# A change to a kernel

A Trainium2 kernel in Tile. Each change is traced through the code before it is run; then its result is given, and at the end why.

## The inputs

From the reference program:

~~~python
D_MODEL = 1024
BATCH = 1
SEQ = 1024
DEPTH = 2
DEC_BATCH = 1
DEC_SEQ = 32
PAST_LEN = 256
CHUNK = 64
N_MIXERS = 2
N_SGU_LAYERS = (DEPTH + 1) // 2
N_POOL_LAYERS = DEPTH // 2
D_SGU = 2 * D_MODEL
SGU_GROUPS = 8
SGU_GROUP_DIM = D_SGU // SGU_GROUPS
SGU_LEN = 128
POOL_WINDOWS = (2, 4, 8, 16)
POOL_GROUPS = len(POOL_WINDOWS)
POOL_GROUP_DIM = D_MODEL // POOL_GROUPS
POOL_MAX_W = max(POOL_WINDOWS)
POOL_STATE = POOL_MAX_W - 1
D_FF = 4 * D_MODEL
N_MOD = 6
EPS = 1e-6
kernel_name = "hybrid_sgu_pool_stream_encoder_step"
_drawn_inputs = setup_inputs
def setup_inputs(seed: int = 0) -> dict:
    key = jax.random.key(seed)
    ks = jax.random.split(key, 20)
    f32 = jnp.float32
    nrm = lambda k, shape, s=1.0: (jax.random.normal(k, shape, f32) * s)
    return {
        "x_prompt": nrm(ks[0], (BATCH, SEQ, D_MODEL)),
        "x_sample": nrm(ks[1], (DEC_BATCH, DEC_SEQ, D_MODEL)),
        "cache_pool": nrm(ks[2], (N_POOL_LAYERS, DEC_BATCH, POOL_STATE, D_MODEL)),
        "c_prompt": nrm(ks[3], (BATCH, D_MODEL)),
        "c_sample": nrm(ks[4], (DEC_BATCH, D_MODEL)),
        "g_norm": 1.0 + nrm(ks[5], (DEPTH, 4, D_MODEL), 0.05),
        "w_ada": nrm(ks[6], (DEPTH, D_MODEL, N_MOD * D_MODEL), 0.5 * D_MODEL ** -0.5),
        "b_ada": nrm(ks[7], (DEPTH, N_MOD * D_MODEL), 0.02),
        "sgu_w_in": nrm(ks[8], (N_SGU_LAYERS, D_MODEL, 2 * D_SGU), D_MODEL ** -0.5),
        "sgu_g_v": 1.0 + nrm(ks[9], (N_SGU_LAYERS, D_SGU), 0.05),
        "sgu_w_s": nrm(ks[10], (N_SGU_LAYERS, SGU_GROUPS, SGU_LEN, SGU_LEN), SGU_LEN ** -0.5),
        "sgu_b_s": 1.0 + nrm(ks[11], (N_SGU_LAYERS, SGU_GROUPS, SGU_LEN), 0.1),
        "sgu_w_out": nrm(ks[12], (N_SGU_LAYERS, D_SGU, D_MODEL), D_SGU ** -0.5),
        "pool_w_grp": nrm(ks[13], (N_POOL_LAYERS, POOL_GROUPS, POOL_GROUP_DIM, POOL_GROUP_DIM), POOL_GROUP_DIM ** -0.5),
        "pool_scale": 1.0 + nrm(ks[14], (N_POOL_LAYERS, D_MODEL), 0.1),
        "ffn_w_up": nrm(ks[15], (DEPTH, D_MODEL, D_FF), D_MODEL ** -0.5),
        "ffn_w_down": nrm(ks[16], (DEPTH, D_FF, D_MODEL), D_FF ** -0.5),
    }
def setup_inputs(seed=0):
    import zlib
    import numpy as np
    out = dict(_drawn_inputs(seed))
    spreads = {}
    factors = {}
    for name, (base, spread) in spreads.items():
        noise = np.random.default_rng([zlib.crc32(name.encode()), seed]).standard_normal(out[name].shape)
        drawn = base * np.exp(spread * noise) if base else spread * noise
        out[name] = __import__('jax').numpy.asarray(drawn.astype(out[name].dtype))
    for name, factor in factors.items():
        out[name] = (out[name] * factor).astype(out[name].dtype)
    return out
~~~

## The kernel

This version passes the check below. Parts that the changes do not touch are left out, as marked.

~~~python
from collections import deque
from contextlib import ExitStack
import concourse.bass as bass
import concourse.tile as tile
from concourse import mybir
from concourse.masks import make_identity
from concourse._compat import with_exitstack
F32 = mybir.dt.float32
F32R = mybir.dt.float32r
AF = mybir.ActivationFunctionType
ALU = mybir.AluOpType
AX = mybir.AxisListType
P = 128
D = 1024
KB = D // P
SEQ = 1024
DEC = 32
SGU = 2048
FF = 4096
# ... lines 20 to 26 stand in the diff
WINDOWS = (2, 4, 8, 16)
@with_exitstack
def tile_stream_encoder_step(
    ctx: ExitStack,
# ... lines 31 to 53 left out
):
    nc = tc.nc
    act = nc.scalar.activation
    mm = nc.tensor.matmul
    time = {"pe": 0.0, "dve": 0.0}
    def tick(us):
        time["pe"] += us
        time["dve"] = max(time["dve"], time["pe"] - 4.0)
# ... lines 62 to 69 left out
    tt = on_dve(nc.vector.tensor_tensor, 0.16, 930.0)
    stt = on_dve(nc.vector.scalar_tensor_tensor, 0.16, 840.0)
    ts = on_dve(nc.vector.tensor_scalar, 0.1, 930.0)
    def pool(name, **kw):
        return ctx.enter_context(tc.tile_pool(name=name, bufs=1, reuse_waits="tile", **kw))
    const = pool("const")
    work = pool("work")
    psum = pool("psum", space=bass.MemoryType.PSUM)
    dram = pool("dram", space=bass.MemoryType.DRAM)
    ncol = [p + s for _, p, s in TILES]
    segs = [
        [(0, p, 0)] + ([(p, s, 1)] if s else []) for _, p, s in TILES
# ... lines 82 to 96 stand in the diff
    pick = const.tile([P, 36], F32, name="pick")
    nc.vector.memset(pick, 0.0)
    nc.vector.memset(pick[:, 3:4], 1.0)
    inv = const.tile([P, 16], F32, name="inv")
    epsT = const.tile([P, 1], F32, name="eps")
    nc.vector.memset(epsT, EPS * D / P)
    for i in range(16):
# ... lines 104 to 112 stand in the diff
        return psum.tile([P, 512], F32, tag="pd", bufs=3, name=name)
# ... lines 114 to 122 stand in the diff
        return work.tile(shape, F32, tag="x3", bufs=3, name=name)
    def t_raw(name):
        return work.tile([P, 1024], F32, tag="raw", bufs=RAW_SLOTS, name=name)
    rows = [
# ... lines 127 to 135 left out
    vec_rows = [t_m(f"row{i}") for i in range(3)]
    vecs = [
        const.tile([P, sum(k for _, k in parts)], F32, name=f"vec{i}")
        for i, parts in enumerate(rows)
    ]
    def load_vectors(i, part):
# ... lines 142 to 149 left out
    def turn_conditions():
# ... lines 151 to 154 left out
        pt = ps_ms("csilT")
# ... lines 156 to 158 left out
    def turn_vectors():
        for raw, v in zip(vec_rows, vecs):
            n = v.shape[1]
            pt = ps_ms("rowT")
# ... lines 163 to 170 left out
    ssx = const.tile([P, 9], F32, name="ssx")
# ... lines 172 to 223 left out
        gs, _ = mixes[n]
# ... lines 225 to 242 left out
        l, c, _ = passes[n]
# ... lines 244 to 258 left out
    every = list(range(NT))
# ... lines 260 to 265 left out
    passes += [(1, c, [NT - 1]) for c in (6, 7)]
    rest = []
    def some_ada(n):
        for _ in range(min(n, len(rest))):
            add, l, j = rest.pop(0)
            add(l, j)
    for b in range(3):
        add_x(b)
    for q in range(4):
        for j in (8 + 2 * q, 9 + 2 * q, 2 * q, 2 * q + 1):
# ... lines 276 to 285 stand in the diff
    some_ada(8)
    for p in range(2, 4):
        w_vpiece(p)
        some_ada(8)
# ... lines 290 to 296 left out
    for n, (l, c, tiles) in enumerate(passes):
# ... lines 298 to 300 left out
        elif len(tiles) > 1:
# ... lines 302 to 304 left out
    wpos = {k: i for i, k in enumerate(worder)}
    wdone = set()
    raws = {}
    loads = {}
    state = {"issued": 0, "next": 0, "raw": 0, "used": 0, "folds": 0}
    deferred = []
# ... lines 311 to 323 stand in the diff
            kind, key, ap, shape = stream[k]
            if in_raw(k):
                if state["raw"] == RAW_SLOTS:
                    return
                state["raw"] += 1
                r = t_raw(f"raw{k}")
            elif kind == "x":
                r = x_rows[key // 3][:, key % 3] if key < 8 else junk[:, :, P : 2 * P]
            else:
                r = work.tile([P, 1024], F32, tag="W", bufs=W_SLOTS, name=f"raw{k}")
            if kind == "x":
                nr = P if key < 8 else DEC
                i = (nc.scalar if key == 2 else nc.sync).dma_start(
                    r[:nr], ap.rearrange("t (k n) -> t k n", n=P)
# ... lines 338 to 343 left out
    def do_w(key, r):
        wh = work.tile([P, 1024], F32R, tag="W", bufs=W_SLOTS, name="wh_" + "_".join(map(str, key)))
        wl = work.tile([P, 1024], F32R, tag="W", bufs=W_SLOTS, name="wl_" + "_".join(map(str, key)))
# ... lines 347 to 354 left out
    def ada_finish(l, sl, view):
# ... lines 356 to 358 left out
        tt(out=m, in0=view, in1=b.unsqueeze(3).broadcast_to([P, nk // 2, 2, NV]), op=ALU.add)
        which, k0 = sl // 4, 2 * (sl % 4)
        slot = {1: (0, 0), 2: (1, 1), 4: (2, 2), 5: (3, 3)}.get(which)
        if slot is not None:
            cf, gi = slot
# ... lines 364 to 404 left out
    def do_ada(l, sl, q, r, w):
        nq = w // 128
        if q == 0:
            aas = [
                work.tile([P, 512], F32, tag="aa", bufs=2, name=f"aa{l}_{sl}_{w}_{i}")
# ... lines 410 to 461 left out
    def defer(step, us=None):
        at = 0.0 if us is None else max(time["pe"], time["dve"]) + us
        deferred.append((at, step))
    def run_deferred(force=False):
        n = len(deferred)
        while n > 0 and (force or deferred[0][0] <= time["pe"]):
            deferred.pop(0)[1]()
            n -= 1
    def x_squares(b, r):
        nr = P if b < 8 else DEC
        act(
# ... lines 473 to 483 stand in the diff
            for i in range(4):
                k = half * 4 + i
# ... lines 486 to 492 stand in the diff
            else:
                act(out=dst, in_=src, func=AF.Copy)
    x_turns = deque()
    def do_x(b, r):
# ... lines 497 to 499 left out
        else:
            x_turns.append(lambda: x_turn(b, r))
# ... lines 502 to 509 left out
    def stream_step():
        k = state["next"]
        kind, key, ap, shape = stream[k]
# ... lines 513 to 533 left out
    def stream_waits():
        kind, key = stream[state["next"]][:2]
# ... lines 536 to 539 left out
        return kind in ("ada", "wide") and time["dve"] > time["pe"] + 0.5
# ... lines 541 to 558 left out
    def pull(force=False):
# ... lines 560 to 570 left out
        try:
            step = next(f[1])
# ... lines 573 to 593 left out
    def spread(t, ss, tag, out, dg):
        npr, nsm = TILES[t][1], TILES[t][2]
        blk = [(c * P, P) for c in range(npr // P)] + ([(npr, nsm)] if nsm else [])
        nb = len(blk)
        ms, r0, q = t_st(f"ms_{tag}"), t_st(f"r0_{tag}"), t_st(f"q_{tag}")
        ts(ms[:, :nb], ss[:, :nb], 1.0 / D, EPS, op0=ALU.mult, op1=ALU.add)
        act(out=r0[:, :nb], in_=ms[:, :nb], func=AF.Sqrt)
        nc.vector.reciprocal(out=r0[:, :nb], in_=r0[:, :nb])
        tt(out=q[:, :nb], in0=r0[:, :nb], in1=r0[:, :nb], op=ALU.mult)
        stt(out=q[:, :nb], in0=q[:, :nb], scalar=-0.5, in1=ms[:, :nb], op0=ALU.mult, op1=ALU.mult)
        stt(out=r0[:, :nb], in0=q[:, :nb], scalar=1.5, in1=r0[:, :nb], op0=ALU.add, op1=ALU.mult)
        yield False
        pb = ps_ms(f"pb_{tag}")
        for b, (c0, w) in enumerate(blk):
            act(out=dg[:w, c0 : c0 + w], in_=ident[:w, :w], func=AF.Copy, scale=r0[:w, b : b + 1])
        for b, (c0, w) in enumerate(blk):
            mm(pb[:, c0 : c0 + w], ones[:w, :], dg[:w, c0 : c0 + w], start=True, stop=True)
        out.append(pb)
        yield False
    class Stat:
        def __init__(self, t, tag, split=True):
# ... lines 615 to 621 stand in the diff
                out=sq[:, k, :] if w == 1 else sq[:, k : k + 2, :],
                in_=A(self.t, k) if w == 1 else src,
                func=AF.Square,
            )
            if w == 1:
                for j in [k - 1] if k < 7 else [6, 7] if self.split else [6]:
                    if j == 1 and not self.split:
                        stt(
                            out=sq[:, 0, :],
                            in0=sq[:, 0, :],
                            scalar=epsT,
                            in1=sq[:, j, :],
                            op0=ALU.add,
                            op1=ALU.add,
                        )
                    elif j > 0:
                        tt(out=sq[:, 0, :], in0=sq[:, 0, :], in1=sq[:, j, :], op=ALU.add)
            else:
                for j in [k - 2] if k < 6 else [4, 6]:
                    if j > 0:
                        tt(out=sq[:, 0:2, :], in0=sq[:, 0:2, :], in1=sq[:, j : j + 2, :], op=ALU.add)
                if k == 6:
# ... lines 644 to 650 stand in the diff
                stt(
                    out=b,
                    in0=sq[:, 0, :],
                    scalar=epsT,
                    in1=a.bitcast(F32),
                    op0=ALU.add,
                    op1=ALU.subtract,
                )
        def finish(self, out):
            n = self.n
            yield 1.2
            pn = ps_ms(f"pn_{self.tag}")
            for i, x in enumerate(self.parts):
# ... lines 664 to 670 stand in the diff
            stt(out=q, in0=pn[:, :n], scalar=-0.5 / D, in1=q, op0=ALU.mult, op1=ALU.mult)
            stt(out=r, in0=q, scalar=1.5, in1=r, op0=ALU.add, op1=ALU.mult)
            out.append(r)
            yield False
    def residual(st, l, cf, tag, out, store=True, stat=True):
        t = st.t
        n = ncol[t]
        xos = {}
        def load(k2):
            xos[k2] = t_x(f"xo_{tag}_{k2}", [P, 2, n])
            nc.sync.dma_start(xos[k2], xd[t][:, 2 * k2 : 2 * k2 + 2, :])
        got = []
        yield from st.finish(got)
        r = got[0]
        st2 = Stat(t, tag + "x")
        for half in range(2):
            for k2 in (2 * half, 2 * half + 1):
                load(k2)
            for k2 in (2 * half, 2 * half + 1):
                for k in (2 * k2, 2 * k2 + 1):
                    for c0, w, v in segs[t]:
                        a = A(t, k, c0, w)
                        stt(
                            out=a,
                            in0=a,
                            scalar=coef[:, l, cf, v, k : k + 1],
                            in1=r[:, c0 : c0 + w],
                            op0=ALU.mult,
# ... lines 699 to 711 stand in the diff
        got = []
# ... lines 713 to 728 stand in the diff
                    scalar=coef[:, l, cf, v, k : k + 1],
                    in1=r[:, c0 : c0 + w],
                    op0=ALU.mult,
                    op1=ALU.mult,
                )
                xs.append(a)
            for a, (k, c0, w, v) in zip(xs, part):
                b = mod[:, l, sh * 8 + k, v : v + 1]
                act(out=hh[t][:, k, c0 : c0 + w], in_=a, func=AF.Identity, bias=b, scale=1.0)
            for a, (k, c0, w, v) in zip(xs, part):
                stt(
                    out=hl[t][:, k, c0 : c0 + w],
                    in0=a,
                    scalar=mod[:, l, sh * 8 + k, v : v + 1],
                    in1=hh[t][:, k, c0 : c0 + w].bitcast(F32),
                    op0=ALU.add,
                    op1=ALU.subtract,
                )
# ... lines 747 to 766 stand in the diff
        if b < 8:
            t, c0, m = min(b // 3, 2), (b - 3 * min(b // 3, 2)) * P, P
        else:
            t, c0, m = 2, 256, DEC
        for k in ks:
            wh, wl = need_w(("v", p, k // 2))
            o = (k % 2) * 512
            if b == 8:
                a = hs[k // 4][:, k % 4, :]
                tick(0.46)
                mm(ps[: 2 * m, :], a, wh[:, o : o + 512], start=k == 0, stop=False)
                mm(ps[: 2 * m, :], a, wl[:, o : o + 512], start=False, stop=k == KB - 1)
# ... lines 779 to 781 left out
            tick(0.69)
            a_h = hh[t][:, k, c0 : c0 + m]
            a_l = hl[t][:, k, c0 : c0 + m]
            mm(ps[:m, :], a_h, wh[:, o : o + 512], start=k == 0, stop=False)
# ... lines 786 to 801 left out
    def stream_to(kind, key):
        k = max(i for i, s in enumerate(stream) if s[0] == kind and s[1] == key)
        while state["next"] <= k:
            stream_step()
        run_deferred()
    early_ps = [(ps_dn if b < 3 else ps_up)(f"pv0_{b}") for b in range(5)]
    h0, h1, h2 = (first_norm(t) for t in range(NT))
    def early_mm(bs, q):
        wh, wl = witem[("v", 0, q)]
        for second in (False, True):
            for b in bs:
                t, c0 = b // 3, b % 3 * P
                tick(0.46 if second else 0.92)
                for k in range(2):
                    kb = 2 * q + k
# ... lines 817 to 833 left out
    with tc.manual_schedule():
        load_vectors(2, slice(0, 2))
        issue()
        load_vectors(2, slice(2, 4))
        load_vectors(0, slice(0, 1))
        load_vectors(1, slice(0, 1))
        turn_conditions()
        stream_to("x", 1)
        turn_vectors()
        stream_to("x", 2)
# ... lines 844 to 846 left out
        stream_to("w", ("v", 0, 0))
        pe_folds.pop(0)()
        for q in range(4):
            next(h0)
            if q == 0:
# ... lines 852 to 862 stand in the diff
            if q < 3:
                conditions(q + 1)
                stream_to("w", ("v", 0, q + 1))
                early_mm((3,), q)
                pe_folds.pop(0)()
                early_mm((4,), q)
                if q == 2:
# ... lines 870 to 876 stand in the diff
        ps = ps_ms("pv0_5")
        v_mm(ps, 0, 5, range(KB))
        next(h2)
        early_end((0,))
        stream_to("w", ("v", 1, 1))
        early_end((1, 2))
        stream_to("w", ("v", 1, 2))
        early_end((3,))
        stream_to("w", ("v", 1, 3))
        early_end((4,))
        statistics(h2)
        v_end(ps, 0, 5)
        for _ in h2:
# ... lines 890 to 901 stand in the diff
    def v_rms(t):
        c = slice(3 * t, 3 * t + 3)
        x, m, q = rv[:, c], rms[:, c, 0], rms[:, c, 1]
        nc.vector.tensor_reduce(out=x, in_=ssqv[:, c, :], op=ALU.add, axis=AX.X)
        ts(m, x, 1.0 / SGU, EPS, op0=ALU.mult, op1=ALU.add)
        act(out=x, in_=m, func=AF.Sqrt)
        nc.vector.reciprocal(out=x, in_=x)
        tt(out=q, in0=x, in1=x, op=ALU.mult)
        stt(out=q, in0=q, scalar=-0.5, in1=m, op0=ALU.mult, op1=ALU.mult)
        stt(out=x, in0=q, scalar=1.5, in1=x, op0=ALU.add, op1=ALU.mult)
    v_order = [(1, b) for b in range(6)] + [(p, b) for p in range(2) for b in range(6, 9)]
    v_order += [(p, b) for p in range(2, 4) for b in range(9)]
    time["dve"] = time["pe"] + 8.0
    for p, b in v_order:
        ps = ps_dn(f"pv{p}_{b}")
        v_mm(ps, p, b, range(KB))
# ... lines 918 to 924 stand in the diff
    def sgu_state():
        for q in range(4):
            vs = t_x(f"vst{q}", [P, 512])
            nc.sync.dma_start(vs[:DEC, :], vd[SEQ : SEQ + DEC, q * 512 : (q + 1) * 512])
            gb = t_x(f"gvb{q}", [P, 512])
            nc.sync.dma_start(
                gb[:DEC, :], sgu_g_v[0, q * 512 : (q + 1) * 512].partition_broadcast(DEC)
            )
            stt(
                out=vs[:DEC, :],
                in0=vs[:DEC, :],
                scalar=rv[:DEC, 8:9],
                in1=gb[:DEC, :],
                op0=ALU.mult,
                op1=ALU.mult,
            )
            nc.sync.dma_start(state_sgu_sample[0, 0, :, q * 512 : (q + 1) * 512], vs[:DEC, :])
            yield False
    fillers.append(("state", sgu_state()))
    fold_lag[0] = 0.3
    pending = []
# ... lines 946 to 966 stand in the diff
    sgu = sgu_stack.enter_context(tc.tile_pool(name="sgu", bufs=1, reuse_waits="tile"))
    def sgu_group(g):
        wt = sgu.tile([P, P], F32, tag="wt", bufs=2, name=f"wt{g}")
        nc.sync.dma_start(wt, sgu_w_s[0, g])
        bb = sgu.tile([P, P], F32, tag="bs", bufs=2, name=f"bs{g}")
        nc.scalar.dma_start(bb, sgu_b_s[0, g].partition_broadcast(P))
        def turn():
            pt = ps_ms(f"wsT{g}")
            nc.tensor.transpose(pt[:, :P], wt, ident)
            nc.vector.tensor_copy(wt, pt[:, :P])
            nc.vector.memset(wt[64:P, 0:64], 0.0)
        return wt, bb, [turn]
    def sgu_item(p, t, mix, after):
        gs, tiles = mixes[p]
        last = t == tiles[-1]
        n = ncol[t]
        col0, npr, nsm = TILES[t]
        nch = npr // P
        hid = []
        vls, wrs = {}, {}
        def inputs(g):
            vl = vls[g] = t_x(f"vl{g}_{t}", [P, 3, 256])
            nc.sync.dma_start(
                vl[:, :nch, :],
# ... lines 991 to 999 stand in the diff
                turn.pop()()
            wr = wrs[g] = t_m(f"wr{g}_{t}")
            for c in range(nch):
                b = col0 // P + c
                ts(wr[:, c * P : (c + 1) * P], wt, rv[:, b : b + 1], None, op0=ALU.mult)
            if nsm:
                ts(wr[:nsm, npr : npr + nsm], wt[:nsm, :nsm], rv[:nsm, 8:9], None, op0=ALU.mult)
        us = []
        def up(g, k):
# ... lines 1009 to 1021 stand in the diff
            sps = []
            tick(0.48 * nch + 0.2)
            for k in range(2):
                sp = ps_dn(f"psp{g}_{t}_{k}")
                sps.append(sp)
                for c in range(nch):
                    mm(
                        sp[:, c * P : (c + 1) * P],
                        vl[:, c, k * P : (k + 1) * P],
                        wr[:, c * P : (c + 1) * P],
                        start=True,
                        stop=True,
                    )
# ... lines 1035 to 1050 stand in the diff
                    op0=ALU.mult,
                    op1=ALU.add,
# ... lines 1053 to 1069 stand in the diff
                terms = []
# ... lines 1071 to 1078 stand in the diff
                if after is not None:
                    st.square(d)
                if last and d % 4 == 3:
                    for g in gs:
# ... lines 1083 to 1086 left out
        for j in range(4):
            up(gs[j // 2], j % 2)
# ... lines 1089 to 1093 left out
        pending.append(down)
    def ffn_item(p, t, after):
        l, c, tiles = passes[p]
        last = t == tiles[-1]
        n = ncol[t]
# ... lines 1099 to 1113 stand in the diff
                wh, wl = need_w(("dn", p, d // 2))
                terms = []
# ... lines 1116 to 1123 stand in the diff
                if after is not None:
                    st.square(d)
                    if l == 1 and t == NT - 1:
                        scale_last(d)
# ... lines 1128 to 1130 left out
                if last and d % 2 == 1:
# ... lines 1132 to 1135 left out
        for j in range(4):
            up(j)
# ... lines 1138 to 1140 left out
        pending.append(down)
# ... lines 1142 to 1150 left out
        for c0, w, v in segs[t]:
            a = A(t, d, c0, w)
            act(out=a, in_=a, func=AF.Copy, scale=coef[:, 1, 3, v, d : d + 1])
    def turn_last(d):
        half = d // 4
        for i, (c0, _, _) in enumerate(LAST):
# ... lines 1157 to 1162 left out
    def mix_to_ffn(st, l):
# ... lines 1164 to 1167 left out
        if l == 1 and t == NT - 1:
            yield 0.5
            for i, (c0, r0, nr) in enumerate(LAST):
                for half in range(2):
                    pt = ps_ms(f"xt{i}_{half}")
                    tick(0.5)
                    for k in range(4):
                        nc.tensor.transpose(
                            pt[:, k * P : (k + 1) * P], A(t, 4 * half + k, c0, P), ident
                        )
                    xt = t_x(f"xt{i}_{half}", [P, 512])
                    act(out=xt[r0 : r0 + nr, :], in_=pt[r0 : r0 + nr, :], func=AF.Copy)
                    d = slice(half * 512, half * 512 + 512)
                    nc.sync.dma_start(xtd[r0 : r0 + nr, i, d], xt[r0 : r0 + nr, :])
                    yield False
        need_ada(l, 4)
        yield from modulate(out[0], l, 2, 3)
    def to_ffn0(st):
        fillers.append((f"ffn0_{st.t}", mix_to_ffn(st, 0)))
    for p, (gs, tiles) in enumerate(mixes):
        mix = {g: sgu_group(g) for g in gs}
        for t in tiles:
# ... lines 1190 to 1195 stand in the diff
        n = ncol[t]
        npr, nsm = TILES[t][1], TILES[t][2]
        def run():
            need_ada(0, 5)
            out = []
            yield from residual(st, 0, 3, f"r2_0_{t}", out)
            need_ada(1, 1)
            got = []
            yield from out[0].finish(got)
# ... lines 1205 to 1211 stand in the diff
                    pt = ps_ms(f"cacheT{half}")
                    for i in range(4):
                        k = half * 4 + i
                        nc.tensor.transpose(
                            pt[:, i * 16 : i * 16 + 15], cr[:15, i * P : (i + 1) * P], ident[:15, :15]
                        )
                    nc.vector.tensor_copy(
                        pool_ext["e"][:, half * 4 : half * 4 + 4, 1:16],
                        pt[:, :64].rearrange("p (a b) -> p a b", a=4)[:, :, 0:15],
                    )
                nc.vector.memset(pool_ext["e"][:, :, 0:1], 0.0)
                yield False
            for k in range(KB):
                for c0, w, v in segs[t]:
                    a = A(t, k, c0, w)
                    stt(
# ... lines 1228 to 1231 left out
                        op0=ALU.mult,
                        op1=ALU.mult,
                    )
                    dst = a if v == 0 else pool_ext["e"][:, k, 16 : 16 + w]
                    act(
                        out=dst,
                        in_=a,
                        func=AF.Identity,
                        bias=mod[:, 1, k, v : v + 1],
# ... lines 1241 to 1290 stand in the diff
                        tt(
                            out=cur[:, :, HALO : HALO + win],
                            in0=cur[:, :, HALO : HALO + win],
                            in1=inv[:, 0:win].unsqueeze(1).broadcast_to([P, 2, win]),
                            op=ALU.mult,
                        )
                        tt(
                            out=dst[:, :, 0:win],
                            in0=cur[:, :, HALO : HALO + win],
                            in1=hsrc[:, :, 0:win],
                            op=ALU.subtract,
                        )
                    o = win if first else 0
                    stt(
                        out=dst[:, :, o:],
                        in0=body[:, :, o:],
                        scalar=1.0 / win,
                        in1=hsrc[:, :, o:],
# ... lines 1309 to 1312 left out
            sp = Stat(t, f"rp_{t}")
# ... lines 1314 to 1344 left out
    def to_out(st):
        t = st.t
        col0, npr, nsm = TILES[t]
# ... lines 1348 to 1352 left out
        def last():
            turn_last(KB - 2)
            pn = ps_dn("pn_last")
            nb = len(LAST)
# ... lines 1357 to 1390 left out
        def run():
# ... lines 1392 to 1397 left out
            for c0, w, dst in blocks:
                tick(1.0)
                yo = t_raw(f"yo{t}_{c0}")
                for half in range(2):
                    pt = ps_ms(f"yT{t}_{c0}_{half}")
# ... lines 1403 to 1424 left out
def kernel(**inputs):
# ... lines 1426 to 1434 left out
    for name in _INS:
        a = _np.ascontiguousarray(inputs[name])
        arrays[f"in_{name}_dram"] = a
        args.append(
            nc.dram_tensor(
# ... lines 1440 to 1442 left out
    for i, (shape, dtype) in enumerate(_OUTS):
        dt = _mybir.dt.from_np(_np.dtype(dtype))
        args.append(nc.dram_tensor(f"out_{i}_dram", shape, dt, kind="ExternalOutput").ap())
# ... lines 1446 to 1449 left out
~~~

## The check

Each version is built for the chip and then run in the instruction-level simulator with its race detector on. The run must end, and the outputs must be finite and agree with the reference within bounds. A version can fail by a data race, a semaphore race, a deadlock, NaN or inf, wrong values, a read of memory that it has not written, or a refusal by the build. The simulator fills memory that was never written with NaN and refuses most reads of bytes that still belong to an earlier tile. Tile gives a tile its slot at its first write; tiles of one tag take their slots in the order in which the code first writes them, while other ready work may be reordered; a deadlock over slots is found when the kernel is built.

## Change 1, to the kernel above

~~~diff
--- before.py
+++ after.py
@@ -20,7 +20,9 @@
 EPS = 1e-6
 HALO = 16
 NV = 2
-TILES = [(0, 384, 0), (384, 384, 0), (768, 256, DEC)]
+TILES = [(0, 384, 0), (384, 384, DEC), (768, 256, 0)]
+WIDE = 384 + DEC
+X_ORDER = (0, 1, 2, 3, 4, 5, 8, 6, 7)
 NT = len(TILES)
 W_SLOTS = 16
 RAW_SLOTS = 3
@@ -82,15 +84,16 @@
     ]
     hh = [None] * NT
     hl = [None] * NT
-    acc = [const.tile([P, KB, HALO + n], F32, name=f"acc{t}") for t, n in enumerate(ncol)]
+    both = [None]
+    acc = [const.tile([P, KB, n], F32, name=f"acc{t}") for t, n in enumerate(ncol)]
     xd = [dram.tile([P, KB, n], F32, name=f"xd{t}") for t, n in enumerate(ncol)]
     vd = dram.tile([SEQ + DEC, SGU], F32, name="vd")
-    LAST = [(0, 0, P), (P, 0, P), (ncol[-1] - P, P - DEC, DEC)]
+    LAST = [(0, 0, P), (P, 0, P)]
     xtd = dram.tile([P, len(LAST), D], F32, name="xtd")
     ident = const.tile([P, P], F32, name="ident")
     make_identity(nc, ident)
     onesr = const.tile([P, P], F32R, name="ones")
-    one = work.tile([P, 384], F32, tag="c", bufs=3, name="one")
+    one = work.tile([P, WIDE], F32, tag="c", bufs=2, name="one")
     nc.vector.memset(one[:, :P], 1.0)
     nc.vector.tensor_copy(onesr, one[:, :P])
     ones = onesr.bitcast(F32)
@@ -104,9 +107,14 @@
         nc.vector.memset(inv[:, i : i + 1], 1.0 / (i + 1))
     def A(t, kb, c0=0, w=None):
         w = ncol[t] - c0 if w is None else w
-        return acc[t][:, kb, HALO + c0 : HALO + c0 + w]
+        return acc[t][:, kb, c0 : c0 + w]
     def room(part, t, name, dtype=F32):
         return work.tile([P, KB, ncol[t]], dtype, tag=f"h{part}{t}", bufs=1, name=name)
+    def double_room(name, dtype=F32):
+        return work.tile([P, KB, 2, ncol[-1]], dtype, tag="hd", bufs=1, name=name)
+    def halves(x):
+        y = x.rearrange("p k h n -> p (k h n)").rearrange("p (h m) -> p h m", h=2)
+        return y[:, 0], y[:, 1]
     def ps_up(name):
         return psum.tile([P, 512], F32, tag="pu", bufs=2, name=name)
     def ps_dn(name):
@@ -114,9 +122,9 @@
     def ps_ms(name):
         return psum.tile([P, 512], F32, tag="pm", bufs=3, name=name)
     def t_m(name):
-        return work.tile([P, 384], F32, tag="m", bufs=3, name=name)
+        return work.tile([P, WIDE], F32, tag="m", bufs=3, name=name)
     def t_c(name):
-        return work.tile([P, 384], F32, tag="c", bufs=3, name=name)
+        return work.tile([P, WIDE], F32, tag="c", bufs=2, name=name)
     def t_st(name):
         return work.tile([P, 4], F32, tag="st", bufs=6, name=name)
     def t_x(name, shape):
@@ -276,10 +284,10 @@
             add_ada(0, j)
         add_w(*v_item(0, q))
         if q == 0:
-            for b in range(3, 6):
+            for b in (3, 4, 5, 8):
                 add_x(b)
     first_ada = len(stream)
-    for b in range(6, 9):
+    for b in (6, 7):
         add_x(b)
     w_vpiece(1)
     rest += [(add_ada, 0, j) for j in range(16, 40)] + [(add_wide, 0, j) for j in range(40, 48)]
@@ -311,13 +319,13 @@
     def in_raw(k):
         kind, key = stream[k][:2]
         return kind != "x" and not (kind == "ada" and k < first_ada)
+    last_rows, junk = halves(double_room("x_last"))
+    junk = junk.rearrange("p (k n) -> p k n", k=KB)
     x_rows = [
-        room("h", t, f"x_rows{t}")
-        .rearrange("p k n -> p (k n)")[:, : ncol[t] // P * D]
-        .rearrange("p (b k n) -> p b k n", k=KB, n=P)
-        for t in range(NT)
+        room("h", t, f"x_rows{t}").rearrange("p k n -> p (k n)")[:, : ncol[t] // P * D]
+        for t in range(NT - 1)
     ]
-    junk = room("l", NT - 1, "xsq")
+    x_rows = [x.rearrange("p (b k n) -> p b k n", k=KB, n=P) for x in (*x_rows, last_rows)]
     def issue():
         while state["issued"] < len(stream):
             k = state["issued"]
@@ -473,11 +481,10 @@
             out=junk[:nr, :, :P],
             in_=r[:nr],
             func=AF.Square,
-            accum_out=ssx[:nr, b : b + 1],
+            accum_out=ssx[:nr, X_ORDER.index(b) : X_ORDER.index(b) + 1],
         )
     def x_turn(b, r):
-        t = min(b // 3, 2)
-        c0 = (b - 3 * t) * P
+        t, c0 = (b // 3, b % 3 * P) if b < 8 else (1, 384)
         nr = P if b < 8 else DEC
         for half in range(2):
             pt = ps_ms(f"xT{b}_{half}")
@@ -486,7 +493,7 @@
                 nc.tensor.transpose(
                     pt[:, i * nr : (i + 1) * nr], r[:nr, k, :], ident[:nr, :nr]
                 )
-            dst = acc[t][:, half * 4 : half * 4 + 4, HALO + c0 : HALO + c0 + nr]
+            dst = acc[t][:, half * 4 : half * 4 + 4, c0 : c0 + nr]
             src = pt[:, : 4 * nr].rearrange("p (a b) -> p a b", a=4)
             if half == 0 or t == 0:
                 nc.vector.tensor_copy(dst, src)
@@ -615,7 +622,11 @@
             self.t, self.tag, self.n, self.split = t, tag, ncol[t], split
         def square(self, k, src=None):
             if k == 0:
-                self.sq = room("l", self.t, f"sq_{self.tag}")
+                if self.t < NT - 1:
+                    self.sq = room("l", self.t, f"sq_{self.tag}")
+                else:
+                    x = halves(double_room(f"sq_{self.tag}"))[1]
+                    self.sq = x.rearrange("p (k n) -> p k n", k=KB)
             sq = self.sq
             w = 1 if src is None else 2
             act(
@@ -644,7 +655,8 @@
                     tt(out=sq[:, 0, :], in0=sq[:, 0, :], in1=sq[:, 1, :], op=ALU.add)
             if k + w == KB and self.split:
                 self.parts = [
-                    work.tile([P, 384], F32R, tag=g, bufs=3, name=f"s{g}_{self.tag}") for g in "cm"
+                    work.tile([P, WIDE], F32R, tag=g, bufs=b, name=f"s{g}_{self.tag}")
+                    for g, b in (("c", 2), ("m", 3))
                 ]
                 a, b = (x[:, : self.n] for x in self.parts)
                 act(out=a, in_=sq[:, 0, :], func=AF.Identity, bias=epsT)
@@ -664,7 +676,7 @@
                 mm(pn[:, :n], onesr, x[:, :n], start=i == 0, stop=i == 1)
             tick(0.4)
             q = t_m(f"q_{self.tag}")[:, :n]
-            r = work.tile([P, 384], F32, tag="rr", bufs=2, name=f"r_{self.tag}")[:, :n]
+            r = work.tile([P, WIDE], F32, tag="rr", bufs=2, name=f"r_{self.tag}")[:, :n]
             act(out=r, in_=pn[:, :n], func=AF.Abs_reciprocal_sqrt, scale=1.0 / D)
             act(out=q, in_=r, func=AF.Square)
             yield 2.5
@@ -699,13 +711,13 @@
                             op1=ALU.mult,
                         )
                     yield True
-                a = acc[t][:, 2 * k2 : 2 * k2 + 2, HALO:]
+                a = acc[t][:, 2 * k2 : 2 * k2 + 2, :]
                 tt(out=a, in0=a, in1=xos[k2], op=ALU.add)
                 if stat:
                     st2.square(2 * k2, a)
                 yield k2 % 2 == 0
         if store:
-            nc.sync.dma_start(xd[t], acc[t][:, :, HALO:])
+            nc.sync.dma_start(xd[t], acc[t])
         out.append(st2)
     def modulate(st, l, cf, sh, keep=False):
         t = st.t
@@ -713,16 +725,21 @@
         yield from st.finish(got)
         yield from apply(t, l, cf, sh, got[0])
     def apply(t, l, cf, sh, r, keep=False):
-        hh[t] = room("h", t, f"hh{l}_{cf}_{t}", F32R)
-        hl[t] = room("l", t, f"hl{l}_{cf}_{t}", F32R)
+        if t < NT - 1:
+            hh[t] = room("h", t, f"hh{l}_{cf}_{t}", F32R)
+            hl[t] = room("l", t, f"hl{l}_{cf}_{t}", F32R)
+        else:
+            both[0] = double_room(f"hd{l}_{cf}", F32R)
+            hh[t], hl[t] = both[0][:, :, 0, :], both[0][:, :, 1, :]
         parts = [[(k, *seg) for seg in segs[t]] for k in range(KB)]
-        if keep and len(segs[t]) == 1:
+        if keep and t < NT - 1:
             parts = [parts[k] + parts[k + 1] for k in range(0, KB, 2)]
         for part in parts:
             xs = []
+            kept = {k: t_m(f"mt{t}_{k}") for k, *_ in part} if keep else {}
             for k, c0, w, v in part:
                 x = A(t, k, c0, w)
-                a = t_m(f"mt{t}_{k}_{v}")[:, :w] if keep else x
+                a = kept[k][:, c0 : c0 + w] if keep else x
                 stt(
                     out=a,
                     in0=x,
@@ -747,20 +764,36 @@
             yield False
     def first_norm(t):
         n = ncol[t]
-        nb = 3
+        b0, nb = ((0, 3), (3, 4), (7, 2))[t]
         cp = t_c(f"r_h0_{t}")
         got = []
-        yield from spread(t, ssx[:, 3 * t : 3 * t + nb], f"h0_{t}", got, cp)
+        yield from spread(t, ssx[:, b0 : b0 + nb], f"h0_{t}", got, cp)
         act(out=cp[:, :n], in_=got[0][:, :n], func=AF.Copy)
         yield "statistics"
         yield from apply(t, 0, 0, 0, cp, keep=True)
-    def products(ps, n, terms):
+    def products(t, ps, terms):
+        n = ncol[t]
         last = len(terms) - 1
-        tick(3 * len(terms) * (0.004 + n / 2265.0))
+        tick(len(terms) * ((3 if t < NT - 1 else 2) * 0.004 + 3 * n / 2265.0))
         for i, (wh, wl, rh, rl) in enumerate(terms):
-            mm(ps[:, :n], wh, rh, start=i == 0, stop=False)
-            mm(ps[:, :n], wh, rl, start=False, stop=False)
-            mm(ps[:, :n], wl, rh, start=False, stop=i == last)
+            if t < NT - 1:
+                mm(ps[:, :n], wh, rh, start=i == 0, stop=False)
+                mm(ps[:, :n], wh, rl, start=False, stop=False)
+                mm(ps[:, :n], wl, rh, start=False, stop=i == last)
+            elif i < last:
+                mm(ps, wh, rl, start=i == 0, stop=False)
+                mm(ps[:, :n], wl, rh, start=False, stop=False)
+            else:
+                mm(ps[:, :n], wl, rh, start=False, stop=False)
+                mm(ps, wh, rl, start=False, stop=True)
+    def gather(t, ps, out, func):
+        n = ncol[t]
+        if t == NT - 1:
+            act(out=out, in_=ps[:, n : 2 * n], func=AF.Copy)
+            tt(out=out, in0=out, in1=ps[:, :n], op=ALU.add)
+            act(out=out, in_=out, func=func)
+        else:
+            act(out=out, in_=ps[:, :n], func=func)
     ssqv = const.tile([P, 9, 4], F32, name="ssqv")
     nc.vector.memset(ssqv, 1.0)
     def v_mm(ps, p, b, ks):
@@ -852,11 +885,12 @@
                 late_lo.pop()()
             early_mm((0, 1, 2), q)
             if q == 0:
-                stream_to("x", 5)
+                stream_to("x", 8)
                 next(h1)
                 x_turns.popleft()()
                 x_turns.popleft()()
                 next(h1)
+                x_turns.popleft()()
                 x_turns.popleft()()
                 statistics(h1)
             next(h1)
@@ -870,7 +904,7 @@
                     stream_to("x", 6)
             else:
                 early_mm((3, 4), q)
-        stream_to("x", 8)
+        stream_to("x", 7)
         while x_turns:
             x_turns.popleft()()
         next(h2)
@@ -890,12 +924,12 @@
             pass
     hs = []
     for half in range(2):
-        x = work.tile([P, 384], F32R, tag="rr", bufs=2, name=f"hs{half}")[:, : 8 * DEC].rearrange(
+        x = work.tile([P, WIDE], F32R, tag="rr", bufs=2, name=f"hs{half}")[:, : 8 * DEC].rearrange(
             "p (k n) -> p k n", k=4
         )
         ks = slice(4 * half, 4 * half + 4)
-        nc.vector.tensor_copy(x[:, :, 0:DEC], hh[NT - 1][:, ks, 256 : 256 + DEC])
-        nc.vector.tensor_copy(x[:, :, DEC:], hl[NT - 1][:, ks, 256 : 256 + DEC])
+        nc.vector.tensor_copy(x[:, :, 0:DEC], hh[1][:, ks, 384 : 384 + DEC])
+        nc.vector.tensor_copy(x[:, :, DEC:], hl[1][:, ks, 384 : 384 + DEC])
         hs.append(x)
     rv = const.tile([P, 9], F32, name="rv")
     rms = const.tile([P, 9, 2], F32, name="rms")
@@ -918,7 +952,7 @@
         v_end(ps, p, b)
         if p == 2 and b < NT:
             with tc.issue_after(loads[("v", 2, 3)]):
-                nc.sync.dma_start(xd[b], acc[b][:, :, HALO:])
+                nc.sync.dma_start(xd[b], acc[b])
         if p == 3 and b % 3 == 2:
             v_rms(b // 3)
         weave()
@@ -946,21 +980,27 @@
     def flush():
         while pending:
             pending.pop(0)()
-    def t_hid(kind, name):
-        return work.tile([P, 384], F32R, tag="h" + kind, bufs=5, name=name)
-    def split(dst_hi, dst_lo, src, n):
-        act(out=dst_hi[:, :n], in_=src[:, :n], func=AF.Copy)
-        tt(out=dst_lo[:, :n], in0=src[:, :n], in1=dst_hi[:, :n].bitcast(F32), op=ALU.subtract)
+    def split(t, src, name):
+        n = ncol[t]
+        x = work.tile([P, 2 * WIDE], F32R, tag="hid", bufs=5, name=name)
+        step = n if t == NT - 1 else WIDE
+        hi, lo = x[:, :n], x[:, step : step + n]
+        act(out=hi, in_=src[:, :n], func=AF.Copy)
+        tt(out=lo, in0=src[:, :n], in1=hi.bitcast(F32), op=ALU.subtract)
+        return hi, lo if t < NT - 1 else x[:, : 2 * n]
     def accumulate(t, d, ps, first):
         n = ncol[t]
+        parts = [ps[:, :n], ps[:, n : 2 * n]] if t == NT - 1 else [ps[:, :n]]
         if first:
-            act(out=A(t, d), in_=ps[:, :n], func=AF.Copy)
-        else:
-            tt(out=A(t, d), in0=A(t, d), in1=ps[:, :n], op=ALU.add)
+            act(out=A(t, d), in_=parts.pop(), func=AF.Copy)
+        for x in parts:
+            tt(out=A(t, d), in0=A(t, d), in1=x, op=ALU.add)
     def up_terms(wkey, t):
         wh, wl = need_w(wkey)
+        def low(k):
+            return hl[t][:, k, :] if t < NT - 1 else both[0][:, k].rearrange("p h n -> p (h n)")
         return [
-            (wh[:, k * P : (k + 1) * P], wl[:, k * P : (k + 1) * P], hh[t][:, k, :], hl[t][:, k, :])
+            (wh[:, k * P : (k + 1) * P], wl[:, k * P : (k + 1) * P], hh[t][:, k, :], low(k))
             for k in range(KB)
         ]
     sgu_stack = ExitStack()
@@ -991,9 +1031,8 @@
                 vd[col0 : col0 + npr, g * 256 : (g + 1) * 256].rearrange("(c p) d -> p c d", p=P),
             )
             if nsm:
-                nc.sync.dma_start(
-                    vl[:nsm, nch, :], vd[SEQ : SEQ + nsm, g * 256 : (g + 1) * 256]
-                )
+                vl_s = vls[g, "s"] = t_c(f"vls{g}_{t}")
+                nc.sync.dma_start(vl_s[:nsm, :256], vd[SEQ : SEQ + nsm, g * 256 : (g + 1) * 256])
         def factors(g):
             wt, _, turn = mix[g]
             while turn:
@@ -1009,13 +1048,13 @@
             if k == 0:
                 inputs(g)
             ps = ps_up(f"pu{g}_{t}_{k}")
-            products(ps, n, up_terms(("u", p, g, k), t))
+            products(t, ps, up_terms(("u", p, g, k), t))
             if k == 0:
                 factors(g)
             if last:
                 w_finish(("u", p, g, k))
             u = t_m(f"u{g}_{t}_{k}")
-            act(out=u[:, :n], in_=ps[:, :n], func=AF.Gelu_apprx_tanh)
+            gather(t, ps, u[:, :n], AF.Gelu_apprx_tanh)
             us.append(u)
         def gate(g):
             vl, wr, bb = vls[g], wrs[g], mix[g][1]
@@ -1035,16 +1074,16 @@
                 if nsm:
                     mm(
                         sp[:, npr : npr + nsm],
-                        vl[:nsm, nch, k * P : (k + 1) * P],
+                        vls[g, "s"][:nsm, k * P : (k + 1) * P],
                         wr[:nsm, npr : npr + nsm],
                         start=True,
                         stop=True,
                     )
             for k, sp in enumerate(sps):
                 f = 2 * g + k
-                s = t_c(f"s{g}_{t}_{k}")
+                u = us.pop(0)[:, :n]
                 stt(
-                    out=s[:, :npr].rearrange("p (c j) -> p c j", j=P),
+                    out=sp[:, :npr].rearrange("p (c j) -> p c j", j=P),
                     in0=sp[:, :npr].rearrange("p (c j) -> p c j", j=P),
                     scalar=gvT[:, f : f + 1],
                     in1=bb.unsqueeze(1).broadcast_to([P, nch, P]),
@@ -1053,17 +1092,15 @@
                 )
                 if nsm:
                     stt(
-                        out=s[:, npr : npr + nsm],
+                        out=sp[:, npr : npr + nsm],
                         in0=sp[:, npr : npr + nsm],
                         scalar=gvT[:, f : f + 1],
                         in1=bb[:, :nsm],
                         op0=ALU.mult,
                         op1=ALU.add,
                     )
-                tt(out=s[:, :n], in0=s[:, :n], in1=us.pop(0)[:, :n], op=ALU.mult)
-                a, b = t_hid("h", f"ush{g}_{t}_{k}"), t_hid("l", f"usl{g}_{t}_{k}")
-                split(a, b, s, n)
-                hid.append((a, b))
+                tt(out=u, in0=sp[:, :n], in1=u, op=ALU.mult)
+                hid.append(split(t, u, f"us{g}_{t}_{k}"))
         def down():
             for d in range(KB):
                 ps = ps_dn(f"po{gs[0]}_{t}_{d}")
@@ -1071,8 +1108,8 @@
                 for j, (a, b) in enumerate(hid):
                     wh, wl = need_w(("o", p, gs[j // 2], d // 4))
                     o = (j % 2) * 512 + (d % 4) * P
-                    terms.append((wh[:, o : o + P], wl[:, o : o + P], a[:, :n], b[:, :n]))
-                products(ps, n, terms)
+                    terms.append((wh[:, o : o + P], wl[:, o : o + P], a, b))
+                products(t, ps, terms)
                 accumulate(t, d, ps, gs[0] == 0)
                 if d == 0 and after is not None:
                     st = Stat(t, f"rs_{t}")
@@ -1099,15 +1136,13 @@
         hid = []
         def up(j):
             ps = ps_up(f"pf{l}_{c}_{t}_{j}")
-            products(ps, n, up_terms(("up", p, j), t))
+            products(t, ps, up_terms(("up", p, j), t))
             if last:
                 w_finish(("up", p, j))
             r = t_m(f"r{l}_{c}_{t}_{j}")
-            act(out=r[:, :n], in_=ps[:, :n], func=AF.Relu)
-            a, b = t_hid("h", f"fh{l}_{c}_{t}_{j}"), t_hid("l", f"fl{l}_{c}_{t}_{j}")
+            gather(t, ps, r[:, :n], AF.Relu)
             act(out=r[:, :n], in_=r[:, :n], func=AF.Square)
-            split(a, b, r, n)
-            hid.append((a, b))
+            hid.append(split(t, r, f"f{l}_{c}_{t}_{j}"))
         def down():
             for d in range(KB):
                 ps = ps_dn(f"pg{l}_{c}_{t}_{d}")
@@ -1116,8 +1151,8 @@
                 for j in range(4):
                     o = j * 256 + (d % 2) * P
                     a, b = hid[j]
-                    terms.append((wh[:, o : o + P], wl[:, o : o + P], a[:, :n], b[:, :n]))
-                products(ps, n, terms)
+                    terms.append((wh[:, o : o + P], wl[:, o : o + P], a, b))
+                products(t, ps, terms)
                 accumulate(t, d, ps, c == 0)
                 if d == 0 and after is not None:
                     st = Stat(t, f"rf{l}_{t}", l == 0 or t < NT - 1)
@@ -1190,6 +1225,8 @@
             sgu_item(p, t, mix, to_ffn0 if gs[-1] == 7 else None)
     sgu_stack.close()
     late = pool("late")
+    halo = late.tile([P, KB, HALO], F32, name="halo")
+    nc.vector.memset(halo, 0.0)
     pool_ext = {}
     def to_pool(st):
         t = st.t
@@ -1205,7 +1242,7 @@
             r = got[0]
             if nsm:
                 ext = t_m("ext")
-                pool_ext["e"] = ext.rearrange("p (k c) -> p k c", k=KB)
+                pool_ext["e"] = ext[:, : KB * 48].rearrange("p (k c) -> p k c", k=KB)
                 for half in range(2):
                     cr = t_x(f"cache{half}", [P, 512])
                     nc.sync.dma_start(cr[:15, :], cache_pool[0, 0, :, half * 512 : (half + 1) * 512])
@@ -1241,50 +1278,71 @@
                         scale=1.0,
                     )
                 yield False
-            if t == 0:
-                nc.vector.memset(acc[0][:, :, 0:HALO], 0.0)
-            if t + 1 < NT:
-                nc.vector.tensor_copy(acc[t + 1][:, :, 0:HALO], acc[t][:, :, n : n + HALO])
-            yield 0.5 if t == NT - 1 else False
-            if t == NT - 1:
-                for src, out_ap, nm in (
-                    (acc[t][:, :, HALO + npr - 16 : HALO + npr], state_pool_prompt[0, 0], "p"),
-                    (pool_ext["e"][:, :, 32:48], state_pool_sample[0, 0], "s"),
-                ):
-                    for half in range(2):
-                        so = t_x(f"stp_{nm}{half}", [P, 512])
-                        pt = ps_ms(f"stT_{nm}{half}")
-                        tick(0.5)
-                        for i in range(4):
-                            nc.tensor.transpose(
-                                pt[:16, i * P : (i + 1) * P], src[:, half * 4 + i, :], ident
-                            )
-                        nc.vector.tensor_copy(so[:16, :], pt[:16, :])
-                        nc.sync.dma_start(out_ap[:, half * 512 : (half + 1) * 512], so[1:16, :])
-                    yield False
-            parts = [(acc[t][:, :, 0 : HALO + npr], npr, 0, "p")]
+            yield 0.5 if nsm or t == NT - 1 else False
+            if nsm or t == NT - 1:
+                if nsm:
+                    src, out_ap, nm = pool_ext["e"][:, :, 32:48], state_pool_sample[0, 0], "s"
+                else:
+                    src, out_ap, nm = acc[t][:, :, npr - 16 : npr], state_pool_prompt[0, 0], "p"
+                for half in range(2):
+                    so = t_x(f"stp_{nm}{half}", [P, 512])
+                    pt = ps_ms(f"stT_{nm}{half}")
+                    tick(0.5)
+                    for i in range(4):
+                        nc.tensor.transpose(
+                            pt[:16, i * P : (i + 1) * P], src[:, half * 4 + i, :], ident
+                        )
+                    nc.vector.tensor_copy(so[:16, :], pt[:16, :])
+                    nc.sync.dma_start(out_ap[:, half * 512 : (half + 1) * 512], so[1:16, :])
+                yield False
+            parts = [(acc[t][:, :, 0:npr], halo, npr, 0, "p")]
             if nsm:
-                parts.append((pool_ext["e"], nsm, npr, "s"))
-            for src, w, dst0, nm in parts:
+                e = pool_ext["e"]
+                parts.append((e[:, :, HALO:], e[:, :, 0:HALO], nsm, npr, "s"))
+            for src, before, w, dst0, nm in parts:
                 for g in range(4):
-                    cur = src[:, 2 * g : 2 * g + 2, :]
+                    g2 = slice(2 * g, 2 * g + 2)
+                    hsrc, b = src[:, g2, :], before[:, g2, :]
+                    cur = None
                     lo = 0
                     step = 1
                     for lev in range(g + 1):
                         nxt = t_x(f"win{t}{nm}{g}_{lev}", [P, 2, HALO + w])
                         lo += step
-                        tt(
-                            out=nxt[:, :, lo:],
-                            in0=cur[:, :, lo:],
-                            in1=cur[:, :, lo - step : HALO + w - step],
-                            op=ALU.add,
-                        )
+                        if lev == 0:
+                            tt(
+                                out=nxt[:, :, HALO + 1 :],
+                                in0=hsrc[:, :, 1:],
+                                in1=hsrc[:, :, : w - 1],
+                                op=ALU.add,
+                            )
+                            tt(
+                                out=nxt[:, :, HALO : HALO + 1],
+                                in0=hsrc[:, :, 0:1],
+                                in1=b[:, :, HALO - 1 :],
+                                op=ALU.add,
+                            )
+                            if g > 0:
+                                tt(
+                                    out=nxt[:, :, 1:HALO],
+                                    in0=b[:, :, 1:],
+                                    in1=b[:, :, : HALO - 1],
+                                    op=ALU.add,
+                                )
+                            if nm == "p" and t < NT - 1:
+                                nc.vector.tensor_copy(b, hsrc[:, :, w - HALO :])
+                        else:
+                            tt(
+                                out=nxt[:, :, lo:],
+                                in0=cur[:, :, lo:],
+                                in1=cur[:, :, lo - step : HALO + w - step],
+                                op=ALU.add,
+                            )
                         cur = nxt
                         step *= 2
                         yield True
                     body = cur[:, :, HALO:]
-                    hsrc = src[:, 2 * g : 2 * g + 2, HALO:]
-                    dst = acc[t][:, 2 * g : 2 * g + 2, HALO + dst0 : HALO + dst0 + w]
+                    dst = acc[t][:, g2, dst0 : dst0 + w]
                     win = WINDOWS[g]
                     first = t == 0
                     if first:
~~~

### Trace

**Step 1. Hunks in order.**
- TILES: the 32 sample columns move to tile 1, so widths go from 384/384/288 to 384/416/256. WIDE is 416 and X_ORDER is new.
- `acc` loses its 16 halo columns. LAST has two blocks. Tag "c" goes from 3 to 2 slots.
- `double_room` (tag "hd", 1 slot) and `halves` are new. Tags "c", "m", "rr" widen to 416.
- Stream order puts x block 8 after 5. `x_rows`, `junk`, `x_squares`, `x_turn` follow.
- `Stat.square` takes tile 2's `sq` from a half of `double_room`, and `first_norm` takes its `ssx` columns from new pairs; in `apply`, `products`, `gather` tile 2 uses an interleaved hi/lo layout.
- `hs` reads tile 1. `split` uses one tag "hid". `accumulate` and `up_terms` follow.
- SGU: `vls[g, "s"]` in tag "c"; the gate works in PSUM. FFN follows.
- Pool: a `halo` tile in `late`; state outputs are separated; the first window level is split in three.

**Step 2. Does it still fit SBUF?** Bytes per partition:
- `acc`: 3·8·16·4 = −1536.
- Rooms: tile 1 gives +2·1024, tile 2 drops 2·9216, "hd" adds 8·2·256·4 = 16384. Sum 0.
- "c": 3·1536 = 4608 to 2·1664 = 3328, −1280. "m" +384. "rr" +256.
- "hid": 10·1536 to 5·3328, +1280.
- "x3": the largest printed tile goes from [2, 400] (3200) to [2, 416] (3328), +384.

The total is −512, and `halo` adds 8·16·4 = 512 in `late`. The peak does not rise.

**Step 3. Input rows.** "x_last" holds 4096 floats. `halves` gives 2048 for blocks 6 and 7 as [2, 8, 128], and 2048 for `junk` as [8, 256]. Block 8 loads into `junk[:, :, P : 2 * P]`; squares write `junk[:nr, :, :P]`. These are disjoint.

`X_ORDER.index` gives block 8 column 6, block 6 column 7, block 7 column 8. The `first_norm` pairs (0,3), (3,4), (7,2) match, and four columns fit `t_st`. Rows 32..127 of column 6 need an initial value from left-out lines after `ssx`; not decided here.

**Step 4. Are tile 1's columns turned before use?** `stream_to("x", 8)` now covers 3, 4, 5, 8. The pops are 2 + 1 + 1 = 4, all before `statistics(h1)`. `x_turn(8)` writes `acc[1]` columns 384..415. `stream_to("x", 7)` names the last x item, and the drain loop turns 6 and 7 before `next(h2)`.

**Step 5. `kept` in `apply`.** For tile 1 a part has four entries over two k values, so the comprehension calls `t_m` twice per k and keeps the second. Does the dropped tile take an "m" slot? A slot comes with the first write, and the dropped one is never written. Two written tiles are live per part, within three slots. Segments write 0..383 and 384..415 of the kept tile. Four parts match the four `next(h1)`.

**Step 6. "c" with two slots at the start.** First writes: `one`, cp0, cp1, cp2. `one` ends at its copy to `onesr`, so cp1 has a slot beside cp0. h0's four parts end with the q loop, before `next(h2)` needs cp2. This closes.

**Step 7. "hd" with one slot.** x_last's readers are squares and turns, all emitted before h2's `apply`. Later, `sq_*` follows products that read `both[0]`, since `down` follows the ups. The next `hd{l}_{cf}` follows `finish`, whose parts consumed `sq`. Each holder's last reader precedes the next holder's first write.

**Step 8. `products` for tile 2.** With 8 terms: term 0 writes all 512 columns with start, then adds wl·hi to 0..255. Middle terms repeat. Term 7 adds wl·hi first and ends with the full write and stop. Columns 0..255 hold wh·hi + wl·hi and 256..511 hold wh·lo.

The output is 2048 bytes, one bank, which the Trainium skill (PSUM) sets as the limit; the starting matmul clears that whole bank's `has_written` bits and writes all 512 columns, which sets them, so the narrower ones accumulate. `low(k)` is contiguous [2, 256]. In `split`, step n gives the same adjacency.

`gather` copies the low half by ScalarE, then VectorE adds the high half: one PSUM input. `accumulate` pops the low half for the first pass, then adds the high; other passes add both.

**Step 9. Gate in PSUM.** The `stt` reads and writes `sp` in fp32 with `bb` in SBUF; the write is 4-byte, as the Trainium skill (PSUM) requires. Columns 0..383 and 384..415 are both written by matmuls for tile 1. `u` is read in place, then split. It holds its "m" slot longer, but its release needs no later "m" tile.

**Step 10. "c" in the SGU phase.** Could `vls` for two groups plus a Stat part block? Gate's matmuls free each `vls`, and the Stat part is freed by `finish`. The old code took two `s` tiles per gate from this tag and the new one takes none. The exact call order of gate and flush is in left-out lines, so a cycle is neither shown nor fully excluded.

**Step 11. `hs` and sample v.** `hh[1][:, ks, 384:416]` is written by h1. The dead `2, 256` values in `v_mm` belong to b == 8, whose printed matmuls use `hs`.

**Step 12. Pool windows.** `halo` is memset to 0 before tile 0. At level 0, w = 384: `nxt[17:]` gets 383 sums, `nxt[16]` uses `b[15]`, and `nxt[1:16]` gets 15 sums for g > 0. Level 1 reads from index 1 upward; g = 3 ends at lo = 15. All read bytes are written; g = 0 reads only from 16.

The copy into `b` comes after its reads and before `dst` overwrites `acc`, for tiles 0 and 1. Tile 1 copies columns 368..383, prompt only. For the sample, `e` has 48 columns: zero at 0, cache at 1..15, data at 16..47. The state outputs read `e[32:48]` in tile 1 and `acc[2][240:256]` in tile 2, before the windows.

**Step 13. `ext` in tag "m".** It now lives in a middle tile, leaving two slots for a Stat part and a transient `r`. Each `r` ends at its own split, so one slot keeps turning over.

**Step 14. Outputs.** LAST of two blocks covers tile 2's 256 columns. The sample output from tile 1 depends on `blocks` in left-out lines; the loop already carries a width `w`.

**Step 15. Weighing.** No printed line yields a failure. The riskiest new access is the 512-column accumulation with 256-column additions in one bank, closed by `mm(ps, wh, rl, start=i == 0, stop=False)` being first. Slot pressure on "c" is the remaining doubt. The forecast is a pass.

Verdict before the run: it passes the check (chance of passing: 73 in 100).

### Result

The version passed the check. It also gave the right result on a Trainium2 chip.

## Why change 1 passed

A near version read memory that it had not written, or went out of bounds:

~~~text
RuntimeError: Attempt to read data for sbuf tensor hh0_0_1_397 (id: 68) accessed memory that's potentially conflicting with
  - x_rows1_119 (line 112, id: 28)
~~~

From that version to this one:

~~~diff
--- before.py
+++ after.py
@@ -733,11 +733,12 @@
             hh[t], hl[t] = both[0][:, :, 0, :], both[0][:, :, 1, :]
         parts = [[(k, *seg) for seg in segs[t]] for k in range(KB)]
-        if keep and len(segs[t]) == 1:
+        if keep and t < NT - 1:
             parts = [parts[k] + parts[k + 1] for k in range(0, KB, 2)]
         for part in parts:
             xs = []
+            kept = {k: t_m(f"mt{t}_{k}") for k, *_ in part} if keep else {}
             for k, c0, w, v in part:
                 x = A(t, k, c0, w)
-                a = t_m(f"mt{t}_{k}_{v}")[:, :w] if keep else x
+                a = kept[k][:, c0 : c0 + w] if keep else x
                 stt(
                     out=a,
~~~

The fragile place is `apply` for tile 1, which now has two segments per k (columns 0..383 and 384..415). Each part ends in one yield, and the loop over q gives h1 one printed part per trip (`next(h1)`) before `early_mm((3,), q)`, whose lines set `kb = 2 * q + k` for k in 0, 1. So trip q needs blocks 2q and 2q+1 written.

The near version pairs parts only under `len(segs[t]) == 1`. Tile 1 fails that test, so it has 8 parts of one k each. After the first trip only k = 0 stands in `hh0_0_1`, and kb = 1 still holds `x_rows1`, the earlier tile of that room. The message names exactly these two tiles; that the reader is the matmul in `early_mm` is likely, since its operand lines are left out.

Here `if keep and t < NT - 1` gives tile 1 four parts of two blocks. A pair has four segments, and one `t_m` tile per segment would need four live "m" tiles in three slots; `kept[k][:, c0 : c0 + w]` needs two. The deciding rule, that bytes of an earlier tile may not be read, comes from the check as stated and from the message. The near version on a chip: not run.

The trace in hindsight. Step 5 decided it: "Four parts match the four `next(h1)`" is the count that the near version breaks, with 8 parts against 4 calls. The step did not follow it to the reader, `early_mm((3,), q)` with `kb = 2 * q + k`, nor name the old bytes of `x_rows1`; the last step ranked the 512-column accumulation as riskiest instead. Steps 3, 10, 11 and 14 leaned on left-out lines (initial `ssx` values, gate and flush order, the b == 8 branch, the `blocks` list). The pass settles for build and simulator the doubt over tag "c" slots, and the correct chip run agrees with the sums of step 8.

To carry over. When a tile in a hand-ordered generator schedule gains a second segment, recount the parts each `next` writes against the blocks the following matmul reads, and count the live scratch tiles per part against their slots.
